# A change to a kernel

A Trainium2 kernel in raw Bass. Each change is traced through the code before it is run; then its result is given, and at the end why.

## The inputs

From the reference program:

~~~python
D_MODEL = 1024
BATCH = 1
SEQ = 256
DEPTH = 2
N_MEM = 256
HEAD_DIM = 64
SWA_HEADS = 8
SWA_KV_HEADS = 2
SWA_GROUP = SWA_HEADS // SWA_KV_HEADS
WINDOW = 128
SB_HEADS = 8
SB_BLOCK = 128
HGRN_HEAD_DIM = 128
HGRN_HEADS = D_MODEL // HGRN_HEAD_DIM
HGRN_CHUNK = 32
XA_HEADS = 4
XA_HEAD_DIM = D_MODEL // XA_HEADS
D_FF = 128 * ((8 * D_MODEL // 3 + 127) // 128)
CONV_WIDTH = 3
ROPE_THETA = 10000.0
EPS = 1e-6
N_EVEN = (DEPTH + 1) // 2
N_ODD = DEPTH // 2
SWA_Q_W = SWA_HEADS * HEAD_DIM
SWA_KV_W = SWA_KV_HEADS * HEAD_DIM
SB_W = SB_HEADS * HEAD_DIM
AB_IN = SWA_Q_W + 2 * SWA_KV_W + 3 * SB_W
AB_OUT = SWA_Q_W + SB_W
N_MIXERS = 2
POOL_WINDOWS = (2, 4, 8, 16)
POOL_GROUPS = len(POOL_WINDOWS)
POOL_GROUP_DIM = D_MODEL // POOL_GROUPS
N_HEADS = 16
N_KV_GROUPS = 4
HEADS_PER_GROUP = N_HEADS // N_KV_GROUPS
HEAD_DIM_2 = D_MODEL // N_HEADS
Q_DIM = N_HEADS * HEAD_DIM_2
KV_DIM = N_KV_GROUPS * HEAD_DIM_2
N_BRANCHES = 3
CMP_STRIDE = 16
CMP_BLOCK = 2 * CMP_STRIDE
def setup_inputs(seed=0):
    out = dict(first_inputs(seed))
    for name, value in second_inputs(seed + 1).items():
        if name != "x":
            out[name + "_2"] = value
    return out
def setup_inputs(seed=0):
    import zlib
    import numpy as np
    out = dict(_drawn_inputs(seed))
    spreads = {}
    factors = {'norm_cross': 8.0,
     'norm_mem': 5.31,
     'swa_q_norm': 5.954,
     'swa_k_norm': 7.579,
     'hgrn_o_norm': 3.441,
     'xa_q_norm': 8.0,
     'xa_k_norm': 7.681,
     'nsa_pe_k_2': 23.017,
     'nsa_pe_v_2': 3.737,
     'swa_sinks': 8.0}
    for name, (base, spread) in spreads.items():
        noise = np.random.default_rng([zlib.crc32(name.encode()), seed]).standard_normal(out[name].shape)
        drawn = base * np.exp(spread * noise) if base else spread * noise
        out[name] = __import__('jax').numpy.asarray(drawn.astype(out[name].dtype))
    for name, factor in factors.items():
        out[name] = (out[name] * factor).astype(out[name].dtype)
    return out
~~~

## The kernel

This version passes the check below. Parts that the changes do not touch are left out, as marked.

~~~python
from contextlib import ExitStack
import concourse.bass as bass
import numpy as np
from concourse import mybir
F32 = mybir.dt.float32
F32R = mybir.dt.float32r
I32 = mybir.dt.int32
U32 = mybir.dt.uint32
ALU = mybir.AluOpType
ACT = mybir.ActivationFunctionType
AX = mybir.AxisListType.X
P = 128
T = 256
D = 1024
NB = D // P
BLK = T
SLOT = 16 * P
QUARTERS = 4
BANKS = 3
RAWS = 6
DEPTH = 4
# ... lines 22 to 24 left out
HALF = MOE_FF // 2
ALPHA = 4.0 ** 0.25
NCMP = 15
MASKED = -1.0e30
HG_LEVELS = 7
# ... lines 30 to 41 left out
    for layer in range(2):
# ... lines 43 to 61 left out
PHASES, PER_EXPERT, SLOTS = plan()
ARENA = 53184
FIRST = SLOTS - 8 * PER_EXPERT
AHEAD = 3
STREAM = SLOTS + DEPTH
CONST = {}
# ... lines 68 to 84 left out
def build(nc, stream, x_in, mem_in, pos_in, params, consts, stage_consts, w1_in, out):
    ctx = ExitStack()
    with ctx:
# ... lines 88 to 90 left out
        def sb(name, cols, dt=F32):
            at = used[0]
# ... lines 93 to 96 left out
        def over(name, first, cols, dt=F32, skip=0):
            return nc.alloc_sbuf_tensor_at(name, [P, cols], dt, offset=placed[first] + skip * 4)
        def sem(name):
            return ctx.enter_context(nc.semaphore(name))
        raw = [sb(f"raw{i}", SLOT) for i in range(RAWS)]
# ... lines 102 to 106 left out
        ahi = sb("ahi", HALF * BLK, F32R)
        alo = sb("alo", HALF * BLK, F32R)
        hf = sb("hf", NB * BLK)
# ... lines 110 to 112 left out
        stage = sb("stage", 1024)
        zero = sb("zero", P, F32R)
        small = sb("small", 640)
        idx = sb("idx", 16, U32)
        few = sb("few", 1, I32)
# ... lines 118 to 123 stand in the diff
        def C(name, a=0, n=None):
            at, size = CONST[name]
            return const[:, at + a:at + (size if n is None else a + n)]
        def R(name, a=0, n=1):
            return par[:, PARAM[name][0] + a:PARAM[name][0] + a + n]
        def W(block, n=1):
            return work[:, block * BLK:(block + n) * BLK]
        def Wc(col, n):
# ... lines 132 to 134 left out
        def banks(b, n=2):
            return ps[:, b:b + n, :].rearrange("p b c -> p (b c)")
        def r3(ap, b):
            return ap.rearrange("p (b c) -> p b c", b=b)
        raw_loaded = [sem(f"raw_loaded{i}") for i in range(RAWS)]
        hi_ready = sem("hi_ready")
        lo_ready = [sem(f"lo_ready{i}") for i in range(RAWS)]
        slot_used = sem("slot_used")
        banks_drained = sem("banks_drained")
# ... lines 144 to 147 left out
        dve_step = sem("dve_step")
        act_step = sem("act_step")
# ... lines 150 to 153 left out
        stage_loaded = sem("stage_loaded")
# ... lines 155 to 165 left out
        h_ready = sem("h_ready")
# ... lines 167 to 179 left out
        v_turned = sem("v_turned")
        v_copied = sem("v_copied")
# ... lines 182 to 194 left out
        cs_ready = sem("cs_ready")
        d_ready = sem("d_ready")
        a_ready = sem("a_ready")
# ... lines 198 to 203 stand in the diff
        hg_d = sem("hg_d")
        hg_e = sem("hg_e")
        hg_x = sem("hg_x")
        hg_s = sem("hg_s")
        hg_a = sem("hg_a")
        hg_o = sem("hg_o")
        hg_osq = sem("hg_osq")
        hg_gate = sem("hg_gate")
        hg_osum = sem("hg_osum")
        hg_orstd = sem("hg_orstd")
# ... lines 214 to 260 left out
        FEW_TAKE = 24 * BLK
# ... lines 262 to 268 left out
        PROBS = [Wc(10752, 1024), Wc(11776, 1024), hf[:, 0:1024]]
        MEAN_BANK = (4, 0, 3, 0)
        STATS = (0, 32, 576)
        PT = [probs_t[:, 1024 * i:1024 * (i + 1)] for i in range(2)]
        ROPED = (0, 2, 4, 6, 12, 16)
        ROPE_BANK = (3, 4, 5, 6, 0, 1)
# ... lines 275 to 281 stand in the diff
        def key_tiles(kind, qt):
            return 1 if kind != "xa" and qt == 0 else 2
        def units(kind):
# ... lines 285 to 288 left out
            return [(0, qt, 0) for qt in range(2)]
        def hi_at(g, odd=0):
            return (g + odd * PER_EXPERT) % DEPTH
# ... lines 292 to 297 stand in the diff
                    body(pair * 2 + odd, odd)
        def wait_lo(eng, g, e=0):
            eng.wait_ge(lo_ready[g % RAWS], e * (PER_EXPERT // RAWS) + (g // RAWS + 1))
# ... lines 301 to 304 left out
        def _(sp):
            sp.dma_start(x[:, :], x_in).then_inc(x_loaded, 16)
            sp.dma_start(const[:, :], consts).then_inc(params_loaded, 16)
            sp.dma_start(par[:, :], params).then_inc(params_loaded, 16)
# ... lines 309 to 323 stand in the diff
            sp.wait_ge(out_stored, 16 * QUARTERS)
        @block.gpsimd
        def _(pool):
            def split_lo(g, e=0, odd=0):
                pool.wait_ge(hi_ready, e * PER_EXPERT + (g + 1))
                nc.gpsimd.tensor_tensor(wlo[g % RAWS][:, :], raw[g % RAWS][:, :], whi[hi_at(g, odd)][:, :].bitcast(F32),
                                        ALU.subtract).then_inc(lo_ready[g % RAWS], 1)
# ... lines 331 to 342 left out
        def _(act):
            chain = [0]
            def link(ins):
                chain[0] += 1
                ins.then_inc(act_step, 1)
                act.wait_ge(act_step, chain[0])
            def split_hi(g, e=0, odd=0):
                act.wait_ge(raw_loaded[g % RAWS], e * (16 * PER_EXPERT // RAWS) + 16 * (g // RAWS + 1))
                if g >= DEPTH:
                    act.wait_ge(slot_used, e * PER_EXPERT + (g - DEPTH + 1))
                nc.scalar.activation(whi[hi_at(g, odd)][:, :], raw[g % RAWS][:, :], ACT.Copy).then_inc(hi_ready, 1)
            def split_phase(name, then=None):
                ph = PHASES[name]
                for s in range(ph.n):
                    split_hi(ph.g + s + DEPTH)
                    if then is not None and s in then:
                        then[s]()
# ... lines 360 to 420 left out
            act.dma_start(stage[:, :], stage_consts[STAGE["attn"]]).then_inc(stage_loaded, 16)
# ... lines 422 to 424 left out
            def swa_rstd():
                act.wait_ge(head_sums, 1)
                link(nc.scalar.activation(W(23, 5), banks(3, 3)[:, 0:5 * BLK], ACT.Ln, scale=1.0 / 64, bias=C("eps6")))
                nc.scalar.activation(W(23, 5), W(23, 5), ACT.Exp, scale=-0.5).then_inc(head_rstd, 1)
            split_phase("ab_in", {3: swa_rstd})
            softmax_act("swa", SWA_U)
            for st in range(5):
                if st < 4:
# ... lines 433 to 436 left out
                    nc.scalar.activation(SB_T[u % 2], SB_T[u % 2], ACT.Ln, bias=1.0).then_inc(soft_ready, 1)
                if st >= 1:
                    u = st - 1
                    act.wait_ge(d_ready, u + 1)
                    at_least(act, sb_pv_done, u - 1)
                    nc.scalar.activation(PT[u % 2], PROBS[u % 3], ACT.Exp).then_inc(a_ready, 1)
            xa_act(0, "ab_out")
            norm_act(3, D, 1e-6)
            ffn_act(0, True)
            act.dma_start(stage[:, :], stage_consts[STAGE["hgrn"]]).then_inc(stage_loaded, 16)
# ... lines 447 to 471 stand in the diff
            ffn_act(1, True)
            split_phase("pool")
            norm_act(8, D, 1e-5)
            act.dma_start(stage[:, :], stage_consts[STAGE["nsa"]]).then_inc(stage_loaded, 16)
# ... lines 476 to 488 left out
            nc.scalar.activation(Wc(10240, 480), Wc(10240, 480), ACT.Exp).then_inc(cmp_exp, 1)
# ... lines 490 to 493 left out
            nc.scalar.activation(small[:, 504:506], small[:, 504:506], ACT.Exp).then_inc(top2_exp, 1)
            act.wait_ge(x_turned, 1)
            nc.scalar.activation(FEW_TOK, banks(3, 4), ACT.Copy).then_inc(x_tokens, 1)
            def few_keep_hi(e, j):
                act.wait_ge(few_turned, e * (2 * HALF) + (j + 1))
                nc.scalar.activation(few_act(ahi, j % HALF), ps[:, 7, 0:P], ACT.Copy).then_inc(few_act_hi, 1)
# ... lines 500 to 539 left out
        def _(pe):
# ... lines 541 to 559 left out
            def proj_pe(name, h, then=None):
                ph = PHASES[name]
                for s in range(ph.n):
                    proj_slot(ph, s, h=h)
                    if then is not None and s in then:
                        then[s]()
# ... lines 566 to 607 left out
            def turn(dst, src):
                return nc.tensor.transpose(dst, src, C("ident"))
            def softmax_pe(kind, u0, o0, q_at, k_at, v_at, cmp=None):
                us = units(kind)
                branches = 2 if kind == "nsa" else 1
                for step in range(len(us) + 3):
                    if step < len(us):
# ... lines 615 to 618 left out
                        for h in range(4):
                            for last_c, (q, kk) in zip((False, True) if kind == "xa" else (True,), zip(q_at(g, h, qt), k_at(g, h, br))):
                                at = place(kind, h)
# ... lines 622 to 634 left out
                    if step >= 3:
# ... lines 636 to 644 left out
                        for h in range(4):
                            at = 2 * place(kind, h)
# ... lines 647 to 653 left out
                            half = 64 * (h % 2)
# ... lines 655 to 665 left out
            def xa_pe(layer, h):
                proj_pe(f"kv{layer}", h, {1: lambda: norm_pe(layer * 4 + 2)})
                def turn_values():
                    pe.wait_ge(banks_drained, PHASES[f"kv{layer}"].e + PHASES[f"kv{layer}"].n)
                    for tt in range(2):
                        for b in range(8):
                            n = tt * 8 + b
                            last = turn(ps[:, 4 + n // 4, (n % 4) * P:(n % 4 + 1) * P], W(8 + b)[:, tt * P:(tt + 1) * P])
                    last.then_inc(v_turned, 1)
                def head_sums_of(squares_at, src, heads, bank):
                    pe.wait_ge(xa_squares, 5 * layer + squares_at)
                    for n in heads:
                        for b in range(2):
                            last = mm(ps[:, bank + n // 2, (n % 2) * 256:(n % 2 + 1) * 256], C("ones"),
# ... lines 680 to 686 stand in the diff
                                             3: lambda: head_sums_of(5, hf, (2, 3), 6)})
                pe.wait_ge(heads_ready, 2 + layer)
                softmax_pe("xa", XA_U[layer], XA_O[layer],
# ... lines 690 to 692 left out
                proj_pe(f"o{layer}", h + 2)
# ... lines 694 to 712 left out
            pe.wait_ge(banks_drained, PHASES["ab_in"].e + PHASES["ab_in"].n)
# ... lines 714 to 725 left out
            for st in range(6):
# ... lines 727 to 746 left out
                if st >= 2:
# ... lines 748 to 750 left out
                    at_least(pe, o_drained, o - 1)
# ... lines 752 to 755 left out
                    last.then_inc(sb_pv_done, 1)
            proj_pe("ab_out", 2, {1: lambda: norm_pe(1)})
            xa_pe(0, 3)
# ... lines 759 to 791 stand in the diff
                o = lambda t: ps[:, h // 2, (h % 2) * 256 + t * P:(h % 2) * 256 + (t + 1) * P]
# ... lines 793 to 804 stand in the diff
            ffn_pe(1, 12)
            ph = PHASES["pool"]
            wait_lo(pe, ph.g)
            hi, lo = whi[hi_at(ph.g)], wlo[ph.g % RAWS]
            pe.wait_ge(banks_drained, ph.e)
            for g in range(4):
                pe.wait_ge(h_ready, QUARTERS * 12 + g + 1)
# ... lines 812 to 817 left out
                last.then_inc(pool_ps if g < 3 else slot_used, 1)
            layer_norm_pe(0, lambda c: pe.wait_ge(pool_added, c + 1) if c < 3 else pe.wait_ge(banks_drained, ph.e + 1))
            ffn_pe(2, 14)
            layer_norm_pe(1, lambda c: pe.wait_ge(acc_drained, QUARTERS * 2 + c + 1))
            e_nsa = PHASES["nsa_in"].e
            def group_copies():
                pe.wait_ge(banks_drained, e_nsa + 6)
# ... lines 825 to 861 left out
            mm(ps[:, 3, 0:60], C("rot"), small[:, 288:348], start=True, stop=True).then_inc(cmp_rot, 1)
            pe.wait_ge(cmp_roped, 1)
            for qt in range(2):
                for h in range(16):
                    g, rows = h // 4, slice(64 * (h % 2), 64 * (h % 2) + 64)
                    at = (qt * 8 + h // 2) * NCMP
# ... lines 868 to 871 left out
            for n, b0 in enumerate((12, 16)):
                for g in range(4):
                    last = mm(ps[:, 2 * n + g // 2, (g % 2) * 256:(g % 2 + 1) * 256], C(f"dup{g % 2}"), W(b0 + g // 2),
                              start=True, stop=True)
            last.then_inc(dup_ready, 1)
            for n, b0 in enumerate((14, 18)):
                for tt in range(2):
                    for b in range(2):
                        last = turn(ps[:, 6 + n, (tt * 2 + b) * P:(tt * 2 + b + 1) * P], W(b0 + b)[:, tt * P:(tt + 1) * P])
# ... lines 881 to 887 stand in the diff
                    last = turn(ps[0:NCMP, 2 * n + h // 4, (h % 4) * P:(h % 4 + 1) * P],
                                Wc(10240 + ((head % 2) * 16 + (n % 2) * 8 + head // 2) * NCMP, NCMP))
            last.then_inc(cmp_turned, 1)
# ... lines 891 to 898 left out
            layer_norm_pe(2, lambda c: pe.wait_ge(banks_drained, PHASES["nsa_out"].e + c + 1))
            for b in range(NB):
                if b % 2 == 0:
                    pe.wait_ge(x_ready, QUARTERS * 2 + b // 2 + 1)
                mm(ps[0:8, 0, 0:BLK], R("router", b * 8, 8), xb(b), start=(b == 0), stop=(b == NB - 1)).then_inc(logits_t, 1)
# ... lines 904 to 929 left out
            def few_gu(gu, s, e, j):
# ... lines 931 to 934 left out
                for c in range(NB):
                    at = slice(c * P, (c + 1) * P)
# ... lines 937 to 1019 left out
        def _(dve):
            chain, order = [0], [dve_step]
            V = nc.vector
            def step(ins):
                chain[0] = chain[0] + 1
                ins.then_inc(order[0], 1)
            def sync():
                dve.wait_ge(order[0], chain[0])
            def link(ins):
                step(ins)
                sync()
            def split_lo(g, e=0, odd=0):
                dve.wait_ge(hi_ready, e * PER_EXPERT + (g + 1))
                V.tensor_tensor(wlo[g % RAWS][:, :], raw[g % RAWS][:, :], whi[hi_at(g, odd)][:, :].bitcast(F32),
                                ALU.subtract).then_inc(lo_ready[g % RAWS], 1)
            def drain(ph, s, write):
                dve.wait_ge(slot_used, ph.g + s + 1)
                write((ph.g + s) % BANKS, s).then_inc(banks_drained, 1)
            def proj_copy(name, b0, then=None):
                ph = PHASES[name]
                for s in range(ph.n):
                    drain(ph, s, lambda bank, s: V.tensor_copy(Wc(s * 512 + b0 * BLK, 512), ps[:, bank, :]))
                    if then is not None and s in then:
                        then[s]()
                    split_lo(ph.g + s + AHEAD)
                dve.wait_ge(banks_drained, ph.e + ph.n)
# ... lines 1046 to 1066 left out
            def staged(*stages):
                done = {}
                for t in range(QUARTERS + len(stages) - 1):
                    for j, stage_of in enumerate(stages):
                        c = t - j
                        if 0 <= c < QUARTERS:
                            if j:
                                dve.wait_ge(order[0], done[j - 1, c])
                            stage_of(c)
                            done[j, c] = chain[0]
            def to_hi(src):
                return lambda c: step(V.tensor_copy(q4(hh, c), q4(src, c)))
            def to_lo(src):
                return lambda c: V.tensor_tensor(q4(hl, c), q4(src, c), q4(hh, c).bitcast(F32), ALU.subtract).then_inc(h_ready, 1)
            def split_h(src):
                staged(to_hi(src), to_lo(src))
# ... lines 1083 to 1095 left out
            def layer_norm(i, g_at, last=False):
# ... lines 1097 to 1103 left out
                def scale(c):
# ... lines 1105 to 1119 left out
            def softmax_dve(kind, u0, o0, scale, mask, o_blocks):
                us = units(kind)
                branches = 2 if kind == "nsa" else 1
                for st in range(len(us) + 3):
# ... lines 1124 to 1141 left out
                    if 1 <= st <= len(us):
# ... lines 1143 to 1149 left out
                        if kind == "nsa":
                            at = 64 + qt * 48 + g * 12
# ... lines 1152 to 1220 left out
            def split_act(s, f):
                at = slice(s * BLK, (s + 1) * BLK)
                link(V.tensor_copy(ahi[:, at], f))
                V.tensor_tensor(alo[:, at], f, ahi[:, at].bitcast(F32), ALU.subtract).then_inc(act_ready, 1)
            def xa(layer, before):
# ... lines 1226 to 1232 left out
                dve.wait_ge(h_ready, QUARTERS * (3 + 6 * layer))
# ... lines 1234 to 1239 left out
                def query_squares(s):
                    if s == 0:
                        dve.wait_ge(h_ready, QUARTERS * (4 + 6 * layer))
                    dve.wait_ge(banks_drained, e0 + s + 1)
                    V.tensor_tensor(q4(hf, s), W(16 + 2 * s, 2), W(16 + 2 * s, 2), ALU.mult).then_inc(xa_squares, 1)
                def scale_heads(heads, blk, gain, r, after):
                    dve.wait_ge(xa_rstd, 3 * layer + after)
                    for h in heads:
                        for c in range(2):
                            ins = V.scalar_tensor_tensor(out=W(blk + 2 * h + c), in0=W(blk + 2 * h + c), scalar=R(gain, 2 * layer + c),
# ... lines 1250 to 1256 stand in the diff
                    if s == 0:
                        keep_values()
                    if s == 2:
                        scale_heads(range(4), 0, "xa_k", 46, 1)
                proj_copy(f"q{layer}", 16, {s: lambda s=s: after_slot(s) for s in range(4)})
# ... lines 1262 to 1267 left out
            def attention_whole(outputs):
                dve.wait_ge(o_drained, outputs)
                V.memset(small[:, 639:640], 0.0).then_inc(h_ready, QUARTERS)
# ... lines 1271 to 1318 left out
            for st in range(6):
                if st < 4:
# ... lines 1321 to 1323 left out
                    V.tensor_tensor(r3(PROBS[u % 3], 2), r3(banks(0), 2), stage[:, 512:1024].unsqueeze(1).to_broadcast([P, 2, 512]),
                                    ALU.add).then_inc(z_masked, 1)
                if 1 <= st < 5:
# ... lines 1327 to 1329 left out
                    V.scalar_tensor_tensor(out=t, in0=z, scalar=0.0, in1=t, op0=ALU.max, op1=ALU.add).then_inc(sp_ready, 1)
                    dve.wait_ge(cs_ready, u + 1)
                    V.tensor_tensor(z, z, banks(2), ALU.subtract).then_inc(d_ready, 1)
# ... lines 1333 to 1342 left out
            link(V.tensor_tensor(small[:, 408:416], R("lb", 0, 8), R("lb", 8, 8), ALU.max))
            step(V.tensor_tensor(small[:, 400:408], R("lb", 0, 8), small[:, 408:416], ALU.subtract))
            V.tensor_tensor(small[:, 408:416], R("lb", 8, 8), small[:, 408:416], ALU.subtract).then_inc(hg_lb, 1)
            dve.wait_ge(hg_lb_exp, 1)
# ... lines 1347 to 1428 stand in the diff
            pad = 16
            sums = [Wc(4352 * i, NB * (pad + BLK)).rearrange("p (b t) -> p b t", b=NB) for i in range(2)]
            for i in range(2):
                step(V.memset(sums[i][:, :, 0:pad], 0.0))
            dve.wait_ge(stage_loaded, 48)
            xp = x[:, :].rearrange("p (b t) -> p b t", b=NB)
# ... lines 1435 to 1448 left out
            for g in range(4):
                if g < 3:
                    dve.wait_ge(pool_ps, g + 1)
                else:
                    dve.wait_ge(slot_used, PHASES["pool"].g + 1)
# ... lines 1454 to 1496 left out
            rope(small[:, 288:348], ps[:, 3, 0:60], 4, C("cend_cos"), C("cend_sin"), small[:, 348:408]).then_inc(cmp_roped, 1)
# ... lines 1498 to 1509 left out
            V.tensor_tensor(rows_of(pc), rows_of(pc), wide(small[:, 512:544]), ALU.subtract).then_inc(cmp_shifted, 1)
# ... lines 1511 to 1514 left out
            for n in range(4):
                odd, qt = n // 2, n % 2
                rows = small[:, 544 + 8 * n:552 + 8 * n]
                step(V.scalar_tensor_tensor(out=rows, in0=rows, scalar=C("cmp_any", qt, 1),
                                            in1=small[:, 64 + qt * 48 + odd * 3:64 + qt * 48 + odd * 3 + 43:6],
                                            op0=ALU.mult, op1=ALU.mult))
            sync()
# ... lines 1522 to 1528 stand in the diff
                ins = V.tensor_copy(r3(Wc(PCT[n // 2], 2048)[0:NCMP, :], 8)[:, :, (n % 2) * P:(n % 2 + 1) * P],
                                    banks(2 * n)[0:NCMP, :].rearrange("p (h t) -> p h t", h=8))
                if n < 3:
                    step(ins)
            ins.then_inc(cmp_ready, 1)
            softmax_dve("nsa", NSA_U, NSA_O, 64 ** -0.5, lambda qt: stage[:, qt * 256:(qt + 1) * 256], lambda g: (2 * g, 2))
# ... lines 1535 to 1538 left out
            dve.wait_ge(logits_t, NB)
# ... lines 1540 to 1549 left out
            V.tensor_tensor(small[:, 504:506], small[:, 465:474:8], small[:, 464:473:8], ALU.subtract).then_inc(top2_diff, 1)
# ... lines 1551 to 1568 left out
            with dve.If(few_flag(dve)):
                def take_of(n):
                    at, place_at = FEW_TAKE + n * P, 448 + (n % 2) * 8 + n // 2
# ... lines 1572 to 1591 left out
                def few_keep_lo(e, j):
                    at = slice(j % HALF * P, (j % HALF + 1) * P)
                    dve.wait_ge(few_act_hi, e * (2 * HALF) + (j + 1))
                    V.tensor_tensor(alo[:, at], ps[:, 7, 0:P], ahi[:, at].bitcast(F32), ALU.subtract).then_inc(act_ready, 1)
                def add_y(e, r):
                    half = slice(1024 * r, 1024 * (r + 1))
# ... lines 1598 to 1686 left out
def _constants():
# ... lines 1688 to 1712 left out
    for lv in range(1, HG_LEVELS + 1):
        half = P >> lv
# ... lines 1715 to 1723 left out
    for layer in range(2):
# ... lines 1725 to 1735 left out
def kernel(**inputs):
# ... lines 1737 to 1739 left out
    stream = _stream(v)
# ... lines 1741 to 1769 left out
~~~

## The check

Each version is built for the chip and then run in the instruction-level simulator with its race detector on. The run must end, and the outputs must be finite and agree with the reference within bounds. A version can fail by a data race, a semaphore race, a deadlock, NaN or inf, wrong values, a read of memory that it has not written, or a refusal by the build. The simulator fills memory that was never written with NaN and refuses most reads of bytes that still belong to an earlier tile. The race detector takes semaphore waits and drains, with what follows from them, as order. Queue order serves between TensorE's matmuls and transposes, except in the row-tile case below; on another engine it does not order a compute instruction's write after an earlier compute instruction's read, whatever the distance. It also counts as data races, when nothing orders them, two engines on one PSUM bank and 32-partition quadrant, reads included; two matmuls from different row tiles of one tiling mode into one bank and quadrant; and two Pool instructions in which different Q7 cores both read or both write the same 16 partitions, the cores being counted from each operand's start partition. A wait on an engine's compute instruction covers its earlier compute instructions. Most reads of SBUF or PSUM bytes last written under another tensor's name are refused, padding included.

## Change 1, to the kernel above

~~~diff
--- before.py
+++ after.py
@@ -118,6 +118,8 @@
         work = sb("work", 52 * BLK)
         probs_t = over("probs_t", "ahi", 2048)
         hg_values = over("hg_values", "ahi", 2048)
+        hg_d0 = over("hg_d0", "ahi", 2048, skip=2048)
+        hg_d1 = over("hg_d1", "ahi", 2048, skip=4096)
         rope_tmp = over("rope_tmp", "alo", 4 * BLK)
         ps = ctx.enter_context(nc.psum_tensor("ps", [P, 8, 512], F32))
         assert used[0] <= nc.sbuf_base, (used[0], nc.sbuf_base)
@@ -198,6 +200,10 @@
         sb_pv_done = sem("sb_pv_done")
         hg_lb = sem("hg_lb")
         hg_lb_exp = sem("hg_lb_exp")
+        hg_lb_ready = sem("hg_lb_ready")
+        hg_scan = sem("hg_scan")
+        hg_turned = sem("hg_turned")
+        hg_kept = sem("hg_kept")
         hg_sig = sem("hg_sig")
         hg_kf = sem("hg_kf")
         hg_log = sem("hg_log")
@@ -275,7 +281,12 @@
         CMP_GROUPS = 7
         CMP_COLS = (20 * BLK, 24 * BLK)
         PCT = (2048, 8192)
-        HG_D = [W(16, 8), hf[:, :]]
+        HG_D = [hg_d0[:, :], hg_d1[:, :], hf[:, :]]
+        HG_ROUNDS = ["diag", 7, 0, 1, 2, 3, 4, 5, 6]
+        HG_OUT = [W((2 * s + 8) if s < 4 else (2 * s - 8 if s < 8 else 2 * s), 2) for s in range(16)]
+        halves = lambda t, half: t.rearrange("p (n t) -> p n t", t=2 * half)
+        hg_tiles = lambda t: t.rearrange("p (h n t) -> p h n t", h=8, n=2)
+        HG_A = W(40, 12).rearrange("p (h n t) -> p h n t", h=8, n=3)
         SB_T = [Wc(4608 + 1024 * i, 1024) for i in range(2)]
         def place(kind, h):
             return h if kind == "xa" else (h % 2) * 2 + h // 2
@@ -292,6 +303,9 @@
         def at_least(eng, s, value):
             if not (isinstance(value, int) and value <= 0):
                 eng.wait_ge(s, value)
+        def source_of(g):
+            s = g - PHASES["hg_in"].g
+            return g + 4 if 0 <= s < 4 else (g - 4 if 4 <= s < 8 else g)
         def expert_pairs(eng, body):
             with eng.Fori(0, EXPERTS // 2) as pair:
                 for odd in range(2):
@@ -309,15 +323,19 @@
             sp.dma_start(Wc(10752, 256).bitcast(I32), pos_in).then_inc(positions_loaded, 16)
             for k in range(RAWS):
                 sp.dma_start(raw[k][:, :], stream[k]).then_inc(raw_loaded[k], 16)
-            def load(i, k):
-                sp.wait_ge(slot_used, i * RAWS + (k + 1))
-                sp.dma_start(raw[k][:, :], stream[i * RAWS + (k + RAWS)]).then_inc(raw_loaded[k], 16)
-            rounds = (STREAM - RAWS) // RAWS
+            def load(g, source):
+                sp.wait_ge(slot_used, g + (1 - RAWS))
+                sp.dma_start(raw[g % RAWS][:, :], stream[source]).then_inc(raw_loaded[g % RAWS], 16)
+            looped = (FIRST + RAWS - 1) // RAWS * RAWS
+            for g in range(RAWS, looped):
+                load(g, source_of(g))
+            rounds = (STREAM - looped) // RAWS
             with sp.Fori(0, rounds) as i:
                 for k in range(RAWS):
-                    load(i, k)
-            for k in range(STREAM - RAWS - rounds * RAWS):
-                load(rounds, k)
+                    sp.wait_ge(slot_used, i * RAWS + (looped + k + 1 - RAWS))
+                    sp.dma_start(raw[k][:, :], stream[i * RAWS + (looped + k)]).then_inc(raw_loaded[k], 16)
+            for g in range(looped + rounds * RAWS, STREAM):
+                load(g, g)
             for c in range(QUARTERS):
                 sp.wait_ge(x_ready, QUARTERS * 3 + c + 1)
                 sp.dma_start(out[:, c * 512:(c + 1) * 512], x[:, c * 512:(c + 1) * 512]).then_inc(out_stored, 16)
@@ -447,25 +465,59 @@
             norm_act(4, D, 1e-6)
             act.wait_ge(hg_lb, 1)
             nc.scalar.activation(small[:, 416:432], small[:, 400:416], ACT.Exp).then_inc(hg_lb_exp, 1)
-            e_hg = PHASES["hg_in"].e
+            hg = PHASES["hg_in"]
             def gates_of_f():
-                act.wait_ge(banks_drained, e_hg + 8)
+                act.wait_ge(banks_drained, hg.e + 4)
                 nc.scalar.activation(W(32, 8), W(8, 8), ACT.Sigmoid, scale=-1.0)
                 nc.scalar.activation(W(8, 8), W(8, 8), ACT.Sigmoid).then_inc(hg_sig, 1)
-            def log_decay():
-                act.wait_ge(hg_kf, 1)
-                nc.scalar.activation(W(8, 8), W(8, 8), ACT.Ln).then_inc(hg_log, 1)
-            split_phase("hg_in", {8: gates_of_f, 10: log_decay})
-            for lv in range(HG_LEVELS + 1):
-                act.wait_ge(hg_d, lv + 1)
-                if lv:
-                    link(nc.scalar.activation(HG_D[lv % 2], HG_D[lv % 2], ACT.Abs))
-                nc.scalar.activation(HG_D[lv % 2], HG_D[lv % 2], ACT.Exp, scale=-1.0 if lv else 1.0).then_inc(hg_e, 1)
-            act.wait_ge(banks_drained, e_hg + 16)
+            def log_decays():
+                act.wait_ge(hg_sig, 1)
+                act.wait_ge(hg_lb_ready, 1)
+                for h in range(8):
+                    ins = nc.scalar.activation(HG_D[0][:, h * BLK:(h + 1) * BLK], W(8 + h), ACT.Ln,
+                                               scale=small[:, 440 + h:441 + h], bias=small[:, 432 + h:433 + h])
+                ins.then_inc(hg_log, 1)
+                act.wait_ge(hg_log, 1)
+                nc.scalar.activation(HG_D[1], HG_D[0], ACT.Exp).then_inc(hg_e, 1)
+            def decay_factors(k):
+                act.wait_ge(hg_d, k - 1)
+                d = HG_D[k % 3]
+                if HG_ROUNDS[k] == 0:
+                    nc.scalar.activation(hg_tiles(d)[:, :, 0, :], hg_tiles(d)[:, :, 0, :], ACT.Exp)
+                    nc.scalar.activation(hg_tiles(d)[:, :, 1, :], hg_tiles(W(8, 8))[:, :, 1, :], ACT.Exp).then_inc(hg_e, 1)
+                else:
+                    nc.scalar.activation(d, d, ACT.Exp).then_inc(hg_e, 1)
+            for s in range(hg.n):
+                if s >= 8:
+                    act.wait_ge(slot_used, hg.g + s + 1)
+                    act.wait_ge(banks_drained, hg.e + s)
+                    nc.scalar.activation(HG_OUT[s], ps[:, (hg.g + s) % BANKS, :], ACT.Copy).then_inc(banks_drained, 1)
+                split_hi(hg.g + s + DEPTH)
+                if s == 3:
+                    gates_of_f()
+                if s == 4:
+                    log_decays()
+                if s == 9:
+                    act.wait_ge(hg_s, 3)
+                    nc.scalar.activation(HG_A[:, :, 1, :], r3(banks(4), 8), ACT.Copy).then_inc(hg_a, 1)
+                if 6 <= s <= 13 and s != 8:
+                    decay_factors(s - 4 if s < 8 else s - 5)
+                if 10 <= s <= 13:
+                    j = s - 10
+                    act.wait_ge(hg_turned, j + 1)
+                    nc.scalar.activation(r3(hg_values[:, :], 2)[:, :, j * 256:(j + 1) * 256], r3(ps[:, 3, :], 2), ACT.Copy).then_inc(hg_kept, 1)
+            act.wait_ge(banks_drained, hg.e + hg.n)
             nc.scalar.activation(W(24, 8), W(24, 8), ACT.Silu).then_inc(hg_gate, 1)
-            act.wait_ge(hg_osum, 1)
-            link(nc.scalar.activation(W(8, 8), banks(4, 4), ACT.Ln, scale=1.0 / 128, bias=C("eps6")))
-            nc.scalar.activation(W(8, 8), W(8, 8), ACT.Exp, scale=-0.5).then_inc(hg_orstd, 1)
+            for c in range(QUARTERS):
+                act.wait_ge(hg_o, c + 1)
+                nc.scalar.activation(hf[:, c * 512:(c + 1) * 512], ps[:, c, :], ACT.Square).then_inc(hg_osq, 1)
+            for c in range(QUARTERS):
+                act.wait_ge(hg_osum, c + 1)
+                chain[0] += 1
+                nc.scalar.activation(W(8 + 2 * c, 2), ps[:, 4 + c, :], ACT.Ln, scale=1.0 / 128, bias=C("eps6")).then_inc(act_step, 1)
+            for c in range(QUARTERS):
+                act.wait_ge(act_step, chain[0] - 3 + c)
+                nc.scalar.activation(W(8 + 2 * c, 2), W(8 + 2 * c, 2), ACT.Exp, scale=-0.5).then_inc(hg_orstd, 1)
             act.dma_start(stage[:, :], stage_consts[STAGE["pool"]]).then_inc(stage_loaded, 16)
             xa_act(1, "hg_out")
             norm_act(7, D, 1e-6)
@@ -680,7 +732,7 @@
                                       src[:, (2 * n + b) * BLK:(2 * n + b + 1) * BLK], start=(b == 0), stop=(b == 1))
                     last.then_inc(xa_sums, 1)
                 def key_sums():
-                    pe.wait_ge(v_copied, 2 + 2 * layer)
+                    pe.wait_ge(v_copied, 2 + layer)
                     head_sums_of(1, W(32, 8), range(4), 4)
                 proj_pe(f"q{layer}", h + 1, {0: turn_values, 1: key_sums,
                                              2: lambda: head_sums_of(3, hf, (0, 1), 6),
@@ -759,33 +811,39 @@
             norm_pe(3)
             ffn_pe(0, 6)
             norm_pe(4)
-            def hg_turn_values():
-                pe.wait_ge(banks_drained, PHASES["hg_in"].e + 12)
+            hg = PHASES["hg_in"]
+            def hg_turn_values(j):
+                pe.wait_ge(banks_drained, hg.e + 9 + j)
+                at_least(pe, hg_kept, j)
                 for tt in range(2):
-                    for b in range(8):
-                        n = tt * 8 + b
-                        last = turn(ps[:, 4 + n // 4, (n % 4) * P:(n % 4 + 1) * P], W(16 + b)[:, tt * P:(tt + 1) * P])
-                last.then_inc(v_turned, 1)
-            proj_pe("hg_in", 7, {12: hg_turn_values})
-            pe.wait_ge(banks_drained, PHASES["hg_in"].e + PHASES["hg_in"].n)
-            def hg_scores(bank, lhs, rhs, tiles):
+                    for b in range(2):
+                        last = turn(ps[:, 3, (tt * 2 + b) * P:(tt * 2 + b + 1) * P], W(16 + 2 * j + b)[:, tt * P:(tt + 1) * P])
+                last.then_inc(hg_turned, 1)
+            def hg_scores(k):
+                lv, d = HG_ROUNDS[k], HG_D[k % 3]
+                pairs = [(0, 1)] if lv == 0 else [(0, 0), (1, 1)]
+                if k == 0:
+                    pe.wait_ge(hg_kf, 1)
+                    pe.wait_ge(banks_drained, hg.e + 8)
+                else:
+                    pe.wait_ge(hg_x, k)
+                    pe.wait_ge(hg_a, k)
                 for h in range(8):
-                    for n, tt in enumerate(tiles):
-                        col = h * len(tiles) + n
-                        last = mm(ps[:, bank + col // 4, (col % 4) * P:(col % 4 + 1) * P], lhs(h, tt[0]), rhs(h, tt[1]), start=True, stop=True)
+                    for n, (ks, qs) in enumerate(pairs):
+                        keys = W(32 + h) if lv in ("diag", 7) else d[:, h * BLK:(h + 1) * BLK]
+                        queries = W(h) if lv == "diag" else d[:, h * BLK:(h + 1) * BLK]
+                        col = h * len(pairs) + n
+                        last = mm(ps[:, 4 + col // 4, (col % 4) * P:(col % 4 + 1) * P], keys[:, ks * P:(ks + 1) * P],
+                                  queries[:, qs * P:(qs + 1) * P], start=True, stop=True)
                 last.then_inc(hg_s, 1)
-            pe.wait_ge(hg_kf, 1)
-            hg_scores(0, lambda h, t: W(32 + h)[:, t * P:(t + 1) * P], lambda h, t: W(h)[:, t * P:(t + 1) * P], [(0, 0), (1, 1)])
-            for lv in range(HG_LEVELS + 1):
-                pe.wait_ge(hg_x, lv + 1)
-                if lv == 0:
-                    pe.wait_ge(v_copied, 3)
-                else:
-                    pe.wait_ge(hg_a, lv)
-                both = lambda h, t: HG_D[lv % 2][:, h * BLK + t * P:h * BLK + (t + 1) * P]
-                hg_scores(4 - 4 * (lv % 2), both, both, [(0, 1)] if lv == 0 else [(0, 0), (1, 1)])
-            pe.wait_ge(hg_a, HG_LEVELS + 2)
-            pe.wait_ge(v_copied, 3)
+            def after_hg_slot(s):
+                hg_scores(s - 7)
+                if 9 <= s <= 12:
+                    hg_turn_values(s - 9)
+            proj_pe("hg_in", 7, {s: lambda s=s: after_hg_slot(s) for s in range(7, hg.n)})
+            pe.wait_ge(banks_drained, hg.e + hg.n)
+            pe.wait_ge(hg_a, len(HG_ROUNDS))
+            pe.wait_ge(hg_kept, 4)
             A = lambda h, n: Wc(10240 + h * 384 + n * P, P)
             V = lambda h, t: hg_values[:, t * 1024 + h * P:t * 1024 + (h + 1) * P]
             for h in range(8):
@@ -793,12 +851,14 @@
                 mm(o(0), V(h, 0), A(h, 0), start=True, stop=True)
                 mm(o(1), V(h, 0), A(h, 1), start=True, stop=False)
                 last = mm(o(1), V(h, 1), A(h, 2), start=False, stop=True)
-            last.then_inc(hg_o, 1)
-            pe.wait_ge(hg_osq, 1)
-            for h in range(8):
-                last = mm(ps[:, 4 + h // 2, (h % 2) * 256:(h % 2 + 1) * 256], C("ones"), hf[:, h * BLK:(h + 1) * BLK],
-                          start=True, stop=True)
-            last.then_inc(hg_osum, 1)
+                if h % 2 == 1:
+                    last.then_inc(hg_o, 1)
+            for c in range(QUARTERS):
+                pe.wait_ge(hg_osq, c + 1)
+                for h in range(2):
+                    last = mm(ps[:, 4 + c, h * 256:(h + 1) * 256], C("ones"), hf[:, c * 512 + h * 256:c * 512 + (h + 1) * 256],
+                              start=True, stop=True)
+                last.then_inc(hg_osum, 1)
             proj_pe("hg_out", 8, {1: lambda: norm_pe(5)})
             xa_pe(1, 9)
             norm_pe(7)
@@ -881,7 +941,7 @@
             last.then_inc(v_turned, 1)
             pe.wait_ge(cmp_probs, 1)
             pe.wait_ge(dup_copied, 2)
-            pe.wait_ge(v_copied, 5)
+            pe.wait_ge(v_copied, 4)
             for n in range(4):
                 for h in range(8):
                     head = (n // 2) * 8 + h
@@ -1250,7 +1310,7 @@
                                                          in1=W(r + h), op0=ALU.mult, op1=ALU.mult)
                     return ins
                 def keep_values():
-                    dve.wait_ge(v_turned, 2 + 2 * layer)
+                    dve.wait_ge(v_turned, 2 + layer)
                     V.tensor_copy(W(24, 8), banks(4, 4)).then_inc(v_copied, 1)
                 def after_slot(s):
                     query_squares(s)
@@ -1347,82 +1407,95 @@
             link(V.tensor_tensor(small[:, 440:448], small[:, 416:424], small[:, 424:432], ALU.add))
             link(V.reciprocal(small[:, 440:448], small[:, 440:448]))
             link(V.tensor_tensor(small[:, 432:440], small[:, 424:432], small[:, 440:448], ALU.mult))
-            link(V.tensor_scalar(small[:, 440:448], small[:, 432:440], -1.0, 1.0, ALU.mult, ALU.add))
-            def keys_and_decays():
+            V.tensor_scalar(small[:, 440:448], small[:, 432:440], -1.0, 1.0, ALU.mult, ALU.add).then_inc(hg_lb_ready, 1)
+            dve.wait_ge(h_ready, QUARTERS * 7)
+            link(V.memset(hf[:, :], 1.0))
+            step(V.memset(hf[:, 0:NB * BLK:P], 0.0))
+            step(V.memset(W(40, 12), 0.0))
+            hg = PHASES["hg_in"]
+            b, q, key = W(8, 8), W(0, 8), W(32, 8)
+            def hg_keys():
                 dve.wait_ge(hg_sig, 1)
+                dve.wait_ge(hg_lb_ready, 1)
                 for h in range(8):
-                    step(V.tensor_scalar(W(32 + h), W(32 + h), small[:, 440 + h:441 + h], None, ALU.mult))
-                    ins = V.tensor_scalar(W(8 + h), W(8 + h), small[:, 440 + h:441 + h], small[:, 432 + h:433 + h], ALU.mult, ALU.add)
-                    if h < 7:
-                        step(ins)
+                    ins = V.tensor_scalar(W(32 + h), W(32 + h), small[:, 440 + h:441 + h], None, ALU.mult)
                 ins.then_inc(hg_kf, 1)
-                dve.wait_ge(h_ready, QUARTERS * 7)
-                link(V.memset(hf[:, :], 1.0))
-                link(V.memset(hf[:, 0:NB * BLK:P], 0.0))
-                step(V.memset(W(40, 12), 0.0))
             def scan_decays():
                 dve.wait_ge(hg_log, 1)
-                link(V.tensor_tensor_scan(W(8, 8), hf[:, :], W(8, 8), 0.0, ALU.mult, ALU.add))
-            def values_and_first_decays():
-                dve.wait_ge(v_turned, 3)
-                V.tensor_copy(hg_values[:, :], banks(4, 4)).then_inc(v_copied, 1)
-                decays(0)
-                decays(1)
-            A = W(40, 12).rearrange("p (h n t) -> p h n t", h=8, n=3)
-            tiles = lambda t: t.rearrange("p (h n t) -> p h n t", h=8, n=2)
-            b, q, key = W(8, 8), W(0, 8), W(32, 8)
-            halves = lambda t, half: t.rearrange("p (n t) -> p n t", t=2 * half)
-            def keep(lv, n, bank):
-                dve.wait_ge(hg_s, n)
-                mask = stage[:, lv * P:(lv + 1) * P].bitcast(I32)
+                sync()
+                V.tensor_tensor_scan(W(8, 8), hf[:, :], HG_D[0], 0.0, ALU.mult, ALU.add).then_inc(hg_scan, 1)
+            def decays(k):
+                lv, d = HG_ROUNDS[k], HG_D[k % 3]
+                dve.wait_ge(hg_scan, 1)
+                dve.wait_ge(hg_e, 1)
+                if k >= 4:
+                    dve.wait_ge(hg_s, k - 2)
+                if lv == 0:
+                    V.tensor_tensor(hg_tiles(d)[:, :, 0, :], hg_tiles(b)[:, :, 0, P - 1:P].to_broadcast([P, 8, P]),
+                                    hg_tiles(b)[:, :, 0, :], ALU.subtract).then_inc(hg_d, 1)
+                else:
+                    half = P >> lv
+                    middle = halves(b, half)[:, :, half - 1:half].to_broadcast([P, NB * BLK // (2 * half), half])
+                    step(V.tensor_tensor(halves(d, half)[:, :, 0:half], middle, halves(b, half)[:, :, 0:half], ALU.subtract))
+                    V.tensor_tensor(halves(d, half)[:, :, half:2 * half], halves(b, half)[:, :, half:2 * half], middle,
+                                    ALU.subtract).then_inc(hg_d, 1)
+            def weigh(k):
+                lv, d = HG_ROUNDS[k], HG_D[k % 3]
+                half = P >> lv if lv else P
+                dve.wait_ge(hg_e, k)
+                if lv == 7:
+                    dve.wait_ge(banks_drained, hg.e + 8)
+                else:
+                    step(V.tensor_tensor(halves(d, half)[:, :, 0:half], halves(d, half)[:, :, 0:half], halves(key, half)[:, :, 0:half],
+                                         ALU.mult))
+                V.tensor_tensor(halves(d, half)[:, :, half:2 * half], halves(d, half)[:, :, half:2 * half],
+                                halves(q, half)[:, :, half:2 * half], ALU.mult).then_inc(hg_x, 1)
+            def keep(k):
+                lv = HG_ROUNDS[k]
+                if lv == 0:
+                    return
+                at = 0 if lv == "diag" else lv
+                dve.wait_ge(hg_s, k + 1)
+                at_least(dve, hg_a, k)
+                mask = stage[:, at * P:(at + 1) * P].bitcast(I32)
                 for tt in range(2):
-                    ins = V.copy_predicated(A[:, :, 2 * tt, :], mask.unsqueeze(1).to_broadcast([P, 8, P]),
-                                            tiles(banks(bank, 4))[:, :, tt, :])
+                    ins = V.copy_predicated(HG_A[:, :, 2 * tt, :], mask.unsqueeze(1).to_broadcast([P, 8, P]),
+                                            hg_tiles(banks(4, 4))[:, :, tt, :])
                     if tt == 0:
                         step(ins)
                 ins.then_inc(hg_a, 1)
-            def decays(lv):
-                d = HG_D[lv % 2]
-                if lv == 0:
-                    step(V.tensor_tensor(tiles(d)[:, :, 0, :], tiles(b)[:, :, 0, P - 1:P].to_broadcast([P, 8, P]),
-                                         tiles(b)[:, :, 0, :], ALU.subtract))
-                    V.tensor_copy(tiles(d)[:, :, 1, :], tiles(b)[:, :, 1, :]).then_inc(hg_d, 1)
-                else:
-                    half = P >> lv
-                    V.tensor_tensor(halves(d, half), halves(b, half),
-                                    halves(b, half)[:, :, half - 1:half].to_broadcast([P, NB * BLK // (2 * half), 2 * half]),
-                                    ALU.subtract).then_inc(hg_d, 1)
-            proj_copy("hg_in", 0, {8: keys_and_decays, 11: scan_decays, 13: values_and_first_decays})
+            for s in range(hg.n):
+                if s < 8:
+                    drain(hg, s, lambda bank, s: V.tensor_copy(HG_OUT[s], ps[:, bank, :]))
+                if s == 4:
+                    hg_keys()
+                if s == 5:
+                    scan_decays()
+                if 7 <= s <= 14:
+                    weigh(s - 6)
+                if s == 8:
+                    dve.wait_ge(stage_loaded, 32)
+                    sync()
+                if s >= 8:
+                    keep(s - 8)
+                if s in (6, 7):
+                    decays(s - 4)
+                if 9 <= s <= 13:
+                    decays(s - 5)
+                split_lo(hg.g + s + AHEAD)
+            keep(8)
+            def gated(c):
+                dve.wait_ge(hg_osq, c + 1)
+                step(V.scalar_tensor_tensor(out=W(16 + 2 * c, 2), in0=ps[:, c, :], scalar=R("o_norm"), in1=W(24 + 2 * c, 2),
+                                            op0=ALU.mult, op1=ALU.mult))
+            def normed(c):
+                dve.wait_ge(hg_orstd, c + 1)
+                step(V.tensor_tensor(W(16 + 2 * c, 2), W(16 + 2 * c, 2), W(8 + 2 * c, 2), ALU.mult))
+            dve.wait_ge(hg_gate, 1)
+            for c in range(QUARTERS):
+                gated(c)
             sync()
-            dve.wait_ge(stage_loaded, 32)
-            for lv in range(HG_LEVELS + 2):
-                if lv <= HG_LEVELS:
-                    half = P >> lv if lv else P
-                    e_ = xk = HG_D[lv % 2]
-                    dve.wait_ge(hg_e, lv + 1)
-                    step(V.tensor_tensor(halves(xk, half)[:, :, 0:half], halves(e_, half)[:, :, 0:half],
-                                         halves(key, half)[:, :, 0:half], ALU.mult))
-                    V.tensor_tensor(halves(xk, half)[:, :, half:2 * half], halves(e_, half)[:, :, half:2 * half],
-                                    halves(q, half)[:, :, half:2 * half], ALU.mult).then_inc(hg_x, 1)
-                if lv == 0:
-                    keep(0, 1, 0)
-                if lv == 1:
-                    dve.wait_ge(hg_s, 2)
-                    V.tensor_copy(A[:, :, 1, :], r3(banks(4), 8)).then_inc(hg_a, 1)
-                elif lv > 1:
-                    dve.wait_ge(hg_a, lv)
-                    keep(lv - 1, lv + 1, 4 - 4 * ((lv - 1) % 2))
-                if lv + 2 <= HG_LEVELS:
-                    dve.wait_ge(hg_s, lv + 2)
-                    decays(lv + 2)
-            dve.wait_ge(hg_o, 1)
-            link(V.tensor_copy(W(16, 8), banks(0, 4)))
-            V.tensor_tensor(hf[:, :], W(16, 8), W(16, 8), ALU.mult).then_inc(hg_osq, 1)
-            dve.wait_ge(hg_gate, 1)
-            dve.wait_ge(hg_orstd, 1)
-            link(V.tensor_tensor(W(16, 8), W(16, 8), W(8, 8), ALU.mult))
-            link(V.scalar_tensor_tensor(out=W(16, 8), in0=W(16, 8), scalar=R("o_norm"), in1=W(24, 8), op0=ALU.mult, op1=ALU.mult))
-            split_h(W(16, 8))
+            staged(normed, to_hi(W(16, 8)), to_lo(W(16, 8)))
             xa(1, "hg_out")
             rms_norm(7, x, "norm_ffn", 8)
             conv_ffn(1, 1, 1.0)
@@ -1522,7 +1595,7 @@
             V.tensor_tensor(rows_of(pc), rows_of(pc), wide(small[:, 544:576]), ALU.mult).then_inc(cmp_probs, 1)
             dve.wait_ge(dup_ready, 2)
             V.tensor_copy(W(20, 8), banks(0, 4)).then_inc(dup_copied, 1)
-            dve.wait_ge(v_turned, 5)
+            dve.wait_ge(v_turned, 4)
             V.tensor_copy(W(28, 4), banks(6, 2)).then_inc(v_copied, 1)
             dve.wait_ge(cmp_turned, 1)
             for n in range(4):
~~~

### Trace

1. Hunks in order.
   - New names `hg_d0` and `hg_d1` over `ahi` at skips of 2048 and 4096 columns.
   - Four new semaphores: `hg_lb_ready`, `hg_scan`, `hg_turned`, `hg_kept`.
   - `HG_D` becomes a ring of three. `HG_ROUNDS`, `HG_OUT` and `HG_A` are added.
   - `source_of` and the SP loader are rewritten, with stream slots 0..3 and 4..7 of `hg_in` swapped.
   - ACT drains slots 8..15, computes decay factors, copies bank 3, and takes over the squares.
   - PE interleaves scores (banks 4..7) and value turns (bank 3) with projection (banks 0..2).
   - The counts of `v_turned` and `v_copied` are lowered.
   - DVE gets a new slot loop with `weigh`, `keep`, `decays`, then `gated` and `normed`.

2. Loader. The old wait for slot g was `i * RAWS + (k + 1)`, which is g-5. The new one is `g + (1 - RAWS)`, also g-5: g=6 waits for 1. In the Fori, g = looped+6i+k waits for g-5, and since `looped` is a multiple of 6, raw k equals g%6. The tail starts at looped+6*rounds. Every g from 6 to STREAM-1 is loaded once. Slots s=0..3 now carry the old 4..7 (f), and `HG_OUT` sends them to W8,10,12,14. Slots s=4..7 carry q to W0..6, and s≥8 go to W16..30. The permutation is consistent.

3. Space. Does `hg_d1`, at columns 4096..6143 from `ahi`, stay inside ahi+alo, or reach `hf`? Their size is 2*HALF*256, and MOE_FF is left out. `PER_EXPERT // RAWS` used as an exact count, with `odd * PER_EXPERT` mattering modulo 4, suggests a size such as 28 blocks (7168 columns), but no printed line fixes it. This stays unproved; no printed line shows an overlap.

4. First writes there. ACT writes `HG_D[0]` after `hg_sig`, hence after `banks_drained >= hg.e + 4`. PE slots 0..3 of `hg_in` follow the FFN matmuls that read ahi/alo, and DVE's drains follow its own ahi reads. A wait on a compute instruction covers the earlier compute instructions of its engine, so both are ordered. Every read of `hg_d0` or `hg_d1` follows a full write under the same name: eight Ln pieces, then Exp after `act.wait_ge(hg_log, 1)`.

5. Gate constants. `small[:,440:448]` ends with `hg_lb_ready`, which ACT waits for in `log_decays` and DVE in `hg_keys`. Ln takes scale 1-lb and bias lb as [P,1] operands, matching the removed tensor_scalar. The scan waits for `hg_log` and `sync()`, covering the hf mask and the W40 memset. It writes W8 after ACT's reads.

6. Keys. DVE never waits for `hg_kf`, yet `weigh(2)` reads W32. Is that read ordered? `weigh(1)` at s=7 has `dve.wait_ge(banks_drained, hg.e + 8)`, met by DVE's own drain 7, issued after the keys of s=4. That wait covers them and the q copies.

7. Ring counts.
   - `decays(2)` at s=6 gives hg_d 1, `decays(3)` at s=7 gives 2, and k=4..8 at s=9..13 give 3..7. ACT waits k-1 at s=6,7,9..13.
   - hg_e is 1 from `log_decays`, then k after round k; `weigh(k)` waits k.
   - `decays(4)` overwrites HG_D[1] after hg_s 2, which is round 1's scores. `decays(8)` overwrites hf after hg_s 6, which is round 5. `decays(3)` waits hg_scan and hg_e 1, the two readers of HG_D[0].

   No slot is reused early.

8. Values of the factors. Round 7 has half=1: the odd column's difference is log f, so exp(log f) is right. Keys come straight from W32, and the even query columns hold finite extras that mask 7 drops. Column 0 of a tile, where the scan resets, is even. Round 0 uses exp(b127-b) on tile 0 and exp(b) on tile 1; halves with 256 columns multiply them by key and q. Other levels use mid-b and b-mid, both non-positive, so Abs is not needed.

9. Do the engines deadlock?
   - s=7: PE scores(0) needs banks_drained e+8 (DVE s=7).
   - s=8: DVE keep(0) needs hg_s 1.
   - s=9: DVE keep(1) needs hg_s 2, which needs hg_x 1 and hg_a 1, both already given. PE scores(2) needs hg_x 2 (DVE s=8) and hg_a 2 (DVE s=9). ACT then has hg_s 3 and hg_d 3. PE turn(0) needs e+9 from ACT s=8.
   - s=10: PE turn(1) needs hg_kept 1. ACT s=10 needs slot_used g+11, posted by PE's projection before the turn, and hg_d 4 from DVE s=10, which needs hg_e 4 (ACT s=9) and hg_s 3.
   - s=14: weigh(8) needs hg_e 8 from ACT s=13.
   - s=15: scores(8) needs hg_a 8 from keep(7), which needs hg_s 8 from PE s=14. keep(8) brings hg_a to 9.

   Every dependency points backward.

10. Slot waits lost by DVE for s≥8. `split_lo(hg.g+s+3)` writes wlo where slot hg.g+s-3 was read. It waits hi_ready hg.g+s+4, from ACT's split at s-1, which had waited slot_used hg.g+s. That covers the reuse.

11. Shared increments. `banks_drained` passes from DVE to ACT: `act.wait_ge(banks_drained, hg.e + s)` precedes each ACT increment, and DVE's next drain follows `hg_gate`. `hg_a`: ACT's third increment waits hg_s 3, which PE gives only after hg_a 2; keep(3) waits for 3. The increments are in a fixed order.

12. PSUM.
   - Banks 4..7 are rewritten for round k after hg_a k; round 2 fills banks 4 and 5, read by ACT before round 3.
   - Bank 3: `at_least(pe, hg_kept, j)` orders the next turn, and hg_kept 4 the outputs. The value layout gives tt*1024+(2j+b)*128, as `V(h, t)` reads it.
   - Banks 0..3: ACT squares bank c after hg_o c+1, DVE reads it after hg_osq c+1, while PE uses another bank.
   - Banks 4+c: rstd is read per quarter. PE wrote them after hg_a 9.

13. Tail. ACT writes hf after hg_o, behind round 8's scores on PE. Ln overwrites W8 after all decays. The four Ln add 4 to `act_step`; Exp c waits chain-3+c. `gated` has one PSUM input, two SBUF operands at partition 0 and is legal; `sync()` precedes `normed`. `staged` waits, for each quarter, for its preceding stage, and `to_lo` posts h_ready four times. The pool DMA into `stage` follows hg_o, so after every mask read.

14. Removed signals. HGRN no longer posts v_turned or v_copied. xa1 becomes 3 and NSA 4, and `2 + layer` gives 2 and 3. The printed waits agree. Early memsets of hf and W40 come after h_ready 28, a quarter count already posted by norm 4. The first mask read follows stage_loaded 32.

15. Weighing: no printed line gives an unordered access, wrong count or wrong value. The riskiest new access is the hf ring slot, reused from scan mask to decays to squares, closed by `dve.wait_ge(hg_scan, 1)`, `hg_s, k - 2` and hg_o. The residual doubt is the unseen size of ahi+alo. The forecast is a pass.

Verdict before the run: it passes the check (chance of passing: 85 in 100).

### Result

The version passed the check. It also gave the right result on a Trainium2 chip.

## Why change 1 passed

A near version failed with a data race:

~~~text
PsumBankConflict: PSUM bank conflict (core 0): Activation READ(ps) and the earlier DVE READ(ps) both use PSUM bank 0, partitions 0-31, and nothing orders them: the earlier instruction is DVE instruction #601 and engine Activation is only synchronized with DVE instructions through #600.
[cut]
~~~

From that version to this one:

~~~diff
--- before.py
+++ after.py
@@ -1486,5 +1486,5 @@
             keep(8)
             def gated(c):
-                dve.wait_ge(hg_o, c + 1)
+                dve.wait_ge(hg_osq, c + 1)
                 step(V.scalar_tensor_tensor(out=W(16 + 2 * c, 2), in0=ps[:, c, :], scalar=R("o_norm"), in1=W(24 + 2 * c, 2),
                                             op0=ALU.mult, op1=ALU.mult))
~~~

The easiest place to break is the output tail, where two engines read each output bank. PE posts `hg_o` once per bank. ACT then squares bank c after `act.wait_ge(hg_o, c + 1)` and posts `hg_osq`. DVE reads the same `ps[:, c, :]` in `gated(c)`, held by `dve.wait_ge(hg_osq, c + 1)`, so its read starts only after the Square has completed. ACT and DVE may work at once, but on different banks.

The near version waited there for `hg_o`. Both reads of bank 0 then became ready on the same PE increment, with nothing between them. Its message names an Activation read and DVE #601 on bank 0, partitions 0-31, with ACT synchronized only through DVE #600. These are likely the Square of c=0 and `gated(0)`.

The deciding rule is in the check's text, the message and the skill's PSUM page: two engines on one bank and quadrant must be ordered, reads included. That page measured ScalarE-read against VectorE-read collisions on trn2 with error 1004 and mostly wrong data. The near version on the chip was not run. The removed code had only DVE reading banks 0..3, in one copy to W16 before squaring, so no such pair existed.

The trace in hindsight. Step 12 decided it: "DVE reads it after hg_osq c+1" is the very wait that the near version lacks. It also places PE on another bank meanwhile. Step 15 names the `hf` ring slot as riskiest instead, though its closing waits hold.

The ring counts (hg_d 1 to 7, hg_e up to 8, hg_a 9), the loader's g-5 and the 6144-column end of `hg_d1` recount correctly.

Step 3 rested on the left-out MOE_FF and a guessed 28 blocks. The pass shows no harmful overlap in the simulated run but does not give the size.

To carry over. When a change lets ScalarE and VectorE both read a matmul result straight from PSUM, check that one read waits on the other's completion for each bank, not merely that both wait for the matmul.
